# A change to a kernel

A Trainium2 kernel in raw Bass for eight cores. Each change is traced through the code before it is run; then its result is given, and at the end why.

## The inputs

From the reference program:

~~~python
D_MODEL = 1024
BATCH = 8
SEQ = 2048
DEPTH = 2
DEC_BATCH = 128
DEC_SEQ = 1
PAST_LEN = 16384
PAGE_SIZE = 128
N_MIXERS = 2
N_LAYERS_A = (DEPTH + 1) // 2
N_LAYERS_B = DEPTH // 2
D_FF = 2816
CONV_A_WIDTH = 31
CONV_B_WIDTH = 3
RMS_EPS = 1e-6
LN_EPS = 1e-5
FFN_RES_WEIGHT = 0.5
kernel_name = "hybrid_conformer_shortconv_decoder_step"
def setup_inputs(seed: int = 0) -> dict:
    key = jax.random.key(seed)
    ks = iter(jax.random.split(key, 32))
    f32 = jnp.float32
    D = D_MODEL
    def nrm(shape, scale):
        return jax.random.normal(next(ks), shape, f32) * scale
    def gain(shape):
        return 1.0 + 0.02 * jax.random.normal(next(ks), shape, f32)
    return {
        "x_prompt": nrm((BATCH, SEQ, D), 1.0),
        "x_sample": nrm((DEC_BATCH, DEC_SEQ, D), 1.0),
        "state_conv_a": nrm((N_LAYERS_A, DEC_BATCH, CONV_A_WIDTH - 1, D), 1.0),
        "state_conv_b": nrm((N_LAYERS_B, DEC_BATCH, CONV_B_WIDTH - 1, D), 1.0),
        "ffn1_norm": gain((DEPTH, D)),
        "ffn1_w_gate": nrm((DEPTH, D, D_FF), D ** -0.5),
        "ffn1_w_up": nrm((DEPTH, D, D_FF), D ** -0.5),
        "ffn1_w_down": nrm((DEPTH, D_FF, D), D_FF ** -0.5),
        "mix_norm": gain((DEPTH, D)),
        "ffn2_norm": gain((DEPTH, D)),
        "ffn2_w_gate": nrm((DEPTH, D, D_FF), D ** -0.5),
        "ffn2_w_up": nrm((DEPTH, D, D_FF), D ** -0.5),
        "ffn2_w_down": nrm((DEPTH, D_FF, D), D_FF ** -0.5),
        "final_norm": gain((D,)),
        "a_w_pw1": nrm((N_LAYERS_A, D, 2 * D), D ** -0.5),
        "a_b_pw1": nrm((N_LAYERS_A, 2 * D), 0.02),
        "a_w_dw": nrm((N_LAYERS_A, CONV_A_WIDTH, D), CONV_A_WIDTH ** -0.5),
        "a_b_dw": nrm((N_LAYERS_A, D), 0.02),
        "a_ln_g": gain((N_LAYERS_A, D)),
        "a_ln_b": nrm((N_LAYERS_A, D), 0.02),
        "a_w_pw2": nrm((N_LAYERS_A, D, D), D ** -0.5),
        "a_b_pw2": nrm((N_LAYERS_A, D), 0.02),
        "b_w_in": nrm((N_LAYERS_B, D, 3 * D), D ** -0.5),
        "b_w_conv": nrm((N_LAYERS_B, CONV_B_WIDTH, D), CONV_B_WIDTH ** -0.5),
        "b_w_out": nrm((N_LAYERS_B, D, D), D ** -0.5),
    }
~~~

## The kernel

This version passes the check below. Parts that the changes do not touch are left out, as marked.

~~~python
import collections
import contextlib
import numpy as np
import concourse.bass as bass
import concourse.mybir as mybir
from concourse.bass_utils import run_bass_kernel_spmd
F32 = mybir.dt.float32
BF16 = mybir.dt.bfloat16
U8 = mybir.dt.uint8
I16 = mybir.dt.int16
U32 = mybir.dt.uint32
AF = mybir.ActivationFunctionType
ALU = mybir.AluOpType
AX = mybir.AxisListType
NCORES = 8
D = 1024
DFF = 2816
SEQ = 2048
NSAMP = 16
TT = SEQ + NSAMP
KC = 8
CA_W = 31
CB_W = 3
TILES = [(0, 412), (412, 412), (824, 412), (1236, 412), (1648, 416)]
NT = len(TILES)
LASTP = SEQ - TILES[-1][0]
PW2_NEEDS = [(0,), (1,), (2,), (3,), (3, 4)]
CONV_TILES = [(0, 512), (512, 512), (1024, 512), (1536, 512), (2048, 16)]
FFN_GROUPS = [(0, 6), (6, 8), (14, 8)]
RMS_EPS = 1e-6
LN_EPS = 1e-5
C_FFN1N = (0, 8)
C_MIXN = (16, 24)
C_FFN2N = (32, 40)
C_FINN = 48
C_BPW1 = 56
C_BDW = 72
C_LNG = 80
C_LNB = 88
C_BPW2 = 96
C_WDW = 104
C_WCB = 352
C_ID32 = 376
C_EPS_RMS = 408
C_EPS_LN = 409
NCONST = 416
PH = 4
PW = SEQ // PH
JTAPS = [9, 9, 8, 8]
JOFF = [0, 9, 18, 26]
NTAP = 34
VPAD = 8
VW = VPAD + PW
NG = D // 32
DG_SLOTS = 3
NSLOT = 6
SLOT_ELEMS = 2048
HB_W = 2080
O_X = 0
O_XN = O_X + KC * TT * 4
O_HB = O_XN + KC * TT * 2
O_WR = O_HB + KC * HB_W * 2
O_CONST = O_WR + NSLOT * SLOT_ELEMS * 2
O_WQP = O_CONST + NCONST * 4
O_MASK = O_WQP + NG * NTAP * 4
O_ONES = O_MASK + 64
O_ST = O_ONES + 256
O_RS = O_ST + 4096
O_SQ = O_RS + 4096
O_S = O_SQ + 8192
O_CB = O_S
O_DG = O_CB + 16384
O_SM = O_DG + DG_SLOTS * 4 * 9 * 32 * 2
O_VLAST = O_SM
O_VS = O_VLAST + 1024
O_SA = O_VS + 512
O_SO = O_SA + 3840
O_TS = O_SO + 1920
O_CSB = O_TS + 128
O_QS = O_CSB + 512
O_U = O_S
O_T = O_U + 16384
O_SB = O_T + 8192
NPAIR = 2
HALVES = NPAIR
TW = TILES[0][1]
HW = TILES[NT - 1][1] // 2
O_TSUM = O_S
O_TSUM2 = O_TSUM + NPAIR * 4 * 4 * TW * 2
O_WSUM = O_TSUM2 + 3 * 4 * HW * 2
O_WSUM3 = O_WSUM + 4 * 1024
O_ACCB = max(O_SB + 4096, O_QS + 512, O_WSUM3 + 4 * 1024)
ARENA = O_ACCB + 1024
DMA_SCRATCH = 8192
NPLACE = 4
X_PIECES = [4, 2, 2, 1, 1]
SUM_AT = 3
NORMAL_ORDER = [(jj, ti) for jj in range(2) for ti in range(NT)]
FIRST_ORDER = [(0, 0), (0, 1), (1, 0), (1, 1), (0, 2), (1, 2), (0, 3), (1, 3), (0, 4), (1, 4)]
FFN_NORM = [0, 2, 3, 5]
FFN_FIRST_UPDATE = [0, 4, 7, 11]
PW2_UPDATE = 3
BOUT_UPDATE = 10
NORM_AFTER_UPDATE = {2: 1, 3: 2, 6: 3, 9: 4, 10: 5, 13: 6}
NORM_GAIN = [C_FFN1N[0], C_MIXN[0], C_FFN2N[0], C_FFN1N[1], C_MIXN[1], C_FFN2N[1], C_FINN]
FINAL = 6
CONV_ITEMS = [(q, c) for q in range(PH) for c in range(KC)]
NITEM = len(CONV_ITEMS)
class Signal:
    def __init__(self, by, name, step=1):
        self.by = by
        self.name = name
        self.step = step
        self.value = {}
        self.place = {}
    def bind(self, handle, clock):
        self.handle = handle
        self.total = 0
        self.clock = clock
    def up(self, *key):
        self.total += self.step
        self.clock[self.by] = self.clock.get(self.by, 0) + self.step
        assert self.value.setdefault(key, self.total) == self.total, (self.name, key)
        self.place[key] = self.clock[self.by]
        return self.handle, self.step
    def at(self, *key):
        return self, self.value.get(key, self.step), self.place.get(key, self.step)
class Waits:
    def __init__(self):
        self.covered = {}
    def new(self, *marks):
        out = []
        for mark in marks:
            if mark is None:
                continue
            sig, value, place = mark
            if self.covered.get(sig.by, 0) < place:
                self.covered[sig.by] = place
                out.append((sig.handle, value))
        return out
    def must(self, mark):
        sig, value, place = mark
        self.covered[sig.by] = max(self.covered.get(sig.by, 0), place)
        return sig.handle, value
def weight_units():
    def ffn(f):
        for j0, n in FFN_GROUPS:
            for j in range(j0, j0 + n, 2):
                yield f, "gate", j
                yield f, "up", j
            for mp in range(4):
                yield f, "down", j0, mp
    yield from ffn(0)
    for cp in range(4):
        yield "pw1", "a", cp
        yield "pw1", "g", cp
    for mp in range(4):
        yield "pw2", mp
    yield from ffn(1)
    yield from ffn(2)
    for cp in range(4):
        for kind in "chb":
            yield "bin", kind, cp
    for mp in range(4):
        yield "bout", mp
    yield from ffn(3)
UNITS = list(weight_units())
class Order:
    def __init__(self):
        self.use_banks(6)
        self.next_stat = 0
        self.sums_ahead = collections.deque()
        self.sum_place = {}
        self.made = set()
        self.aside = collections.deque()
        self.next_st = 0
        self.later = collections.deque()
        self.sum_bank = {}
    def use_banks(self, n):
        self.banks = collections.deque(range(n))
    def bank(self):
        b = self.banks.popleft()
        self.banks.append(b)
        return b
    def stat(self):
        b = 6 + self.next_stat
        self.next_stat ^= 1
        return b
    def st(self):
        s = self.next_st
        self.next_st ^= 1
        return s
    def queue_norm(self, n, ti, rest=0):
        self.later.append((n, ti, -1))
        for _ in range(rest):
            self.later.append((n, ti, KC))
        for c in range(KC):
            self.later.append((n, ti, c))
    def pump(self, count, hold=False):
        while self.later and count > 0:
            if hold and self.later[0][1] == NT - 1 and self.later[0][2] < 0:
                return
            n, ti, c = self.later.popleft()
            if c < 0:
                self.sum_bank[n, ti] = self.stat()
                if n == FINAL and ti == NT - 1:
                    self.sum_bank[n, ti] = self.bank(), self.sum_bank[n, ti]
                yield "norm_sum", n, ti, self.sum_bank[n, ti]
                yield "norm_root", n, ti, self.sum_bank[n, ti]
                continue
            if c < KC:
                yield "norm_apply", n, ti, c, self.sum_bank[n, ti]
            count -= 1
    def need(self, ti):
        while any(t == ti for (_, t, _) in self.later):
            yield from self.pump(1)
    def whole(self):
        yield from self.ffn(0)
        yield from self.mixer_a()
        yield from self.ffn(1)
        yield from self.ffn(2)
        yield from self.mixer_b()
        yield from self.ffn(3)
        while self.later:
            yield from self.pump(KC)
    def warm(self, n):
        if n:
            yield "warm", n, self.bank()
    def norm_in(self, ti, warm):
        bank = self.stat()
        self.sum_bank[0, ti] = bank
        npiece = KC // X_PIECES[ti]
        for c in range(KC):
            yield "in_sum", ti, c, bank
            if c % npiece == npiece - 1:
                yield from self.warm(warm[c // npiece])
        yield "in_sum_end", ti, bank
        yield "norm_root", 0, ti, bank
        for c in range(KC):
            yield "norm_apply", 0, ti, c, bank
    def products(self, f, j, ti):
        yield from self.need(ti)
        item = f, j, ti, self.bank(), self.bank()
        yield ("products",) + item
        return item
    def gate(self, item):
        yield ("gate",) + item + (self.st(),)
    def pair_done(self, f, j, last):
        yield "refill", (f, "gate", j - j % 2), last
        yield "refill", (f, "up", j - j % 2), last
    def first_group(self):
        yield "in_squares", 0
# ... lines 253 to 262 left out
        order += [(2 * jp + j, ti) for jp in range(3) for ti in (3, 4) for j in range(2)]
        squares = {5: (3, 0), 7: (3, 4), 9: (4, 0), 11: (4, 4)}
        sums = {11: 3, 14: 4}
        for i, (j, ti) in enumerate(order):
            item = yield from self.products(0, j, ti)
# ... lines 268 to 270 left out
            if i == 3:
                yield from self.norm_in(2, (0, 0))
            if i in squares:
                tt, c0 = squares[i]
                for c in range(c0, c0 + 4):
                    yield "square", 0, tt, c
            yield from self.pump(8 if i == 15 else 4)
            if i in sums:
                self.queue_norm(0, sums[i])
            if (j, ti) in ((1, 4), (3, 4), (5, 4)):
                yield from self.pair_done(0, j, ("products", 0, j, ti))
            if (j, ti) == (5, 2):
                self.h_sums(0, 0, 0)
            elif (j, ti) == (5, 3):
                self.h_sums(0, 0, 1)
            if (j, ti) == (1, 4):
                yield from self.next_sums()
            yield from self.spare(2 if ti == 4 and j > 3 else 1)
    def tiled_final_stage(self, kind, upd, key):
        nxt = NORM_AFTER_UPDATE[upd]
        for ti in range(NT):
            for m in range(KC):
                yield (kind,) + key + (m, ti, self.bank())
                yield "square", nxt, ti, m
                yield from self.pump(2 if nxt == FINAL and ti < NT - 1 else 1)
                if nxt != FINAL:
                    if m == SUM_AT and ti > 0:
                        self.queue_norm(nxt, ti - 1)
                elif 0 < ti < NT - 1 and m == 2:
                    self.queue_norm(nxt, ti - 1, 2)
                elif ti == NT - 1 and m == 1:
                    self.queue_norm(nxt, ti - 1, 1)
        self.queue_norm(nxt, NT - 1)
    def plain_pair(self, f, j):
        return j < (6 if f == 0 else 2)
    def plain_last_tile(self, f, j):
        return j < (6 if f == 0 else 4)
    def last_read(self, unit):
        f, kind, j = unit[:3]
        if kind == "down" or self.plain_last_tile(f, j) or j + 2 in (j0 for j0, _ in FFN_GROUPS):
            return 1
        return HALVES
    def start_sums(self, f):
        assert not self.sums_ahead
        self.nsum = 0
        for gi, (j0, n) in enumerate(FFN_GROUPS):
            for j in range(j0, j0 + n, 2):
                if not self.plain_pair(f, j):
                    self.sums_ahead.extend([(f, "gate", j), (f, "up", j)])
            if gi < len(FFN_GROUPS) - 1:
                self.sums_ahead.extend((f, "down", j0, mp) for mp in range(4))
    def next_sums(self, behind=None):
        if self.sums_ahead:
            unit = self.sums_ahead.popleft()
            self.sum_place[unit] = self.nsum % NPLACE
            self.nsum += 1
            yield "weight_sums", unit, self.sum_place[unit], self.nsum == 3, self.last_read(unit), behind
    def x_sums(self, f, gi, p, which):
        for i in which:
            self.aside.append(("x_sum", f, gi, p, i))
    def h_sums(self, f, gi, p):
        for i in (3, 1, 2, 4):
            self.aside.append(("h_sum", f, gi, p, i))
    def spare(self, n):
        for _ in range(n):
            if self.aside:
                self.made.add(self.aside[0])
                yield self.aside.popleft()
    def seven(self, i, unit, banks, gi, p):
        f = unit[0]
        if i in (1, 5, 6, 7, 4):
            kind = "h_sum" if unit[1] == "down" else "x_sum"
            for need in {5: [1], 6: [2], 7: [3], 4: [4]}.get(i, []):
                first = kind == "x_sum" and (need in (1, 3) or p == HALVES)
                assert (kind, f, 0 if first else gi, p, need) in self.made
        yield "seven", i, unit, banks, gi, p, self.sum_place[unit]
    def seven_products(self, f, j, p, release=False):
        gi = sum(j >= j0 for j0, _ in FFN_GROUPS) - 1
        ga, gb, ua, ub, gc, uc = [self.banks.popleft() for _ in range(6)]
        self.banks.extend((gb, ub, ga, gc, ua, uc))
        g = "gate", (ga, gb, gc), f, j, p
        u = "up", (ua, ub, uc), f, j, p
        ug = (f, "gate", j), (ga, gb, gc), gi, p
        uu = (f, "up", j), (ua, ub, uc), gi, p
        key = f, j, p
        hooks = 0 if p == HALVES else 1
        yield from self.seven(1, *ug)
        yield ("first_copy",) + g
        yield from self.seven(2, *ug)
        yield ("sum11",) + g
        yield from self.seven(1, *uu)
        yield ("first_copy",) + u
        yield from self.seven(2, *uu)
        yield ("sum11",) + u
        yield ("quarter", 0, 0, gb, ub, 0) + key
        yield from self.spare(hooks)
        yield from self.seven(6, *ug)
        yield ("second_copy",) + g
        yield from self.seven(5, *ug)
        yield from self.seven(6, *uu)
        yield ("second_copy",) + u
        yield from self.seven(7, *ug)
        yield ("third_copy",) + g
        yield ("sum22",) + g
        yield from self.seven(5, *uu)
        yield from self.seven(7, *uu)
        yield ("third_copy",) + u
        yield ("sum22",) + u
        yield ("quarter", 1, 1, gb, ub, 1) + key
        yield from self.spare(1)
        yield from self.seven(4, *ug)
        yield ("quarter_silu", 1, 0, ga, ua, 0) + key
        yield from self.seven(3, *ug)
        yield ("sum12",) + g
        yield ("quarter_silu", 0, 1, gc, uc, 1) + key
        if release:
            yield from self.next_sums()
        yield from self.seven(4, *uu)
        yield ("quarter_gate", 1, 0, ga, ua, 0) + key
        yield from self.spare(hooks)
        yield from self.seven(3, *uu)
        yield ("sum12",) + u
        yield ("quarter_gate", 0, 1, gc, uc, 1) + key
        yield from self.spare(1)
        if release:
            yield from self.next_sums()
    def seven_downs(self, f, gi, mp):
        a0, b0, a1, b1, c0, c1 = [self.banks.popleft() for _ in range(6)]
        self.banks.extend((b0, b1, c0, a0, c1, a1))
        banks = (a0, b0, c0), (a1, b1, c1)
        unit = f, "down", FFN_GROUPS[gi][0], mp
        last = gi, mp, banks
        for i, p, after in ((1, 0, "clone"), (1, 1, "clone"), (5, 0, "22c"), (2, 0, "11"), (6, 0, "12a"), (5, 1, "22c"), (2, 1, "11"),
                            (6, 1, "12a"), (7, 0, "22a"), (3, 0, "12c"), (7, 1, "22a"), (4, 0, "21"), (3, 1, "12c"), (4, 1, "21")):
            yield from self.seven(i, unit, banks[p], gi, p)
            yield "down_clone" if after == "clone" else "down_add", unit, gi, mp, p, banks[p], after
            if (i, p) in ((6, 1), (4, 1)):
                yield from self.spare(1)
    def ffn(self, f, hold=3):
        rate = 4 if f == 1 else 2
        self.start_sums(f)
        for gi, (j0, n) in enumerate(FFN_GROUPS):
            last = gi == len(FFN_GROUPS) - 1
            if f == 0 and gi == 0:
                yield from self.first_group()
            for j in range(j0, j0 + n, 2):
                if f == 0 and gi == 0:
                    continue
                if j == 0:
                    yield from self.next_sums()
                    yield from self.next_sums()
                    for it, (jj, ti) in enumerate(FIRST_ORDER):
                        item = yield from self.products(f, jj, ti)
                        yield from self.gate(item)
                        yield from self.pump(rate if it < hold else max(rate, 3), hold=it < hold)
                        if it == 3:
                            self.x_sums(f, 0, 0, (3, 1, 2, 4))
                        yield from self.spare(1)
                    yield from self.pair_done(f, j + 1, ("products", f, j + 1, NT - 1))
                    yield from self.next_sums()
                    self.x_sums(f, 0, 1, (3, 1, 2, 4))
                    continue
                turn = not last and j + 2 == j0 + n
                yield from self.seven_products(f, j, 0)
                if turn:
                    self.h_sums(f, gi, 0)
                elif j > 2:
                    yield from self.seven_products(f, j, 1)
                if j == 2:
                    for jj in range(2):
                        item = yield from self.products(f, j + jj, NT - 1)
                        yield from self.gate(item)
                        yield from self.spare(2)
                    self.x_sums(f, 0, HALVES, (3, 1, 2, 4))
                else:
                    yield from self.seven_products(f, j, HALVES, release=not turn)
                if j == 2 or turn:
                    yield from self.seven_products(f, j, 1, release=not turn)
                yield from self.pair_done(f, j, ("seven", (f, "up", j), self.last_read((f, "up", j)), 3))
                if turn:
                    self.h_sums(f, gi, 1)
            if not last:
                def last_tile(ms, n=1):
                    for m in ms:
                        yield "down", f, gi, m, NT - 1, self.bank()
                        yield from self.spare(n)
                yield from last_tile(range(4))
                yield from self.spare(8)
                for _ in range(2):
                    yield from self.next_sums(("h", f, gi))
                for mp in range(4):
                    if f == 0 and gi == 0 and mp in (1, 2):
                        self.x_sums(0, 0, mp - 1, (3, 1))
                    yield from self.seven_downs(f, gi, mp)
                    if mp < 2:
                        yield "refill", (f, "down", j0, mp), ("seven", (f, "down", j0, mp), 1, 4)
                    if mp < 3:
                        yield from self.next_sums()
                self.x_sums(f, gi + 1, 0, (2, 4))
                yield from last_tile(range(4, 6))
                yield "refill", (f, "down", j0, 2), ("down", f, gi, 5, NT - 1)
                yield from last_tile(range(6, 8))
                yield "refill", (f, "down", j0, 3), ("down", f, gi, 7, NT - 1)
                self.x_sums(f, gi + 1, 1, (2, 4))
                yield from self.next_sums(("x", f, gi + 1))
                if f == 0 and gi == 0:
                    self.x_sums(0, 0, HALVES, (3, 1, 2, 4))
            else:
                if f == 0:
                    yield ("taps_load",)
                yield from self.tiled_final_stage("down", FFN_FIRST_UPDATE[f] + gi, (f, gi))
                for mp in range(4):
                    yield "refill", (f, "down", j0, mp), ("down", f, gi, KC - 1, NT - 1)
    def ln_vector(self, q, c):
        i0 = q * KC
        if c == 2:
            yield "z_mean", i0
        elif c == 3:
            yield "z_mean", i0 + 2
            yield "z_root", i0
        elif c == 4:
            yield "z_root", i0 + 2
        elif c in (5, 7):
            yield "z_mean", i0 + (4 if c == 5 else 6)
        elif c in (6, 8):
            yield "z_root", i0 + (4 if c == 6 else 6)
    def ln_scalar(self, q, c):
        if c == 2:
            yield "ln_root", q
        elif c in (3, 4, 6, 8):
            yield "z_silu", q * KC + {3: 0, 4: 2, 6: 4, 8: 6}[c]
    def mixer_a(self):
# ... lines 503 to 507 left out
        for cp in range(4):
            for it, (cc, ti) in enumerate(FIRST_ORDER if cp == 0 else NORMAL_ORDER):
                c = cp * 2 + cc
                yield from self.need(ti)
                yield "pw1", c, ti, self.bank(), self.bank(), self.st()
                yield from self.pump(3, hold=cp == 0 and it < 3)
                if ti == NT - 1:
                    yield "sample_conv", c
# ... lines 516 to 522 left out
        update = None
        for i, (q, c) in enumerate(CONV_ITEMS):
            b = self.bank()
            yield "conv", i, b
            if 3 <= i + 2 < NITEM:
                yield "taps", i + 2
            if update is not None:
                yield update
                update = None
# ... lines 532 to 573 left out
        sums = {(2, 3): 0, (3, 2): 1, (4, 1): 2, (4, 7): 3}
        tail_squares = {3: (0, 1), 4: (2, 3), 5: (4,), 6: (5, 6), 7: (7,)}
        nxt = NORM_AFTER_UPDATE[PW2_UPDATE]
        for ti in range(1, NT):
# ... lines 578 to 595 left out
        for mp in range(4):
            yield "refill", ("pw2", mp), ("pw2", NT - 1, KC - 1)
    def in_proj(self, kind, c, ti):
        yield from self.need(ti)
        b = self.bank()
        yield "in_proj", kind, c, ti, b
        return b
    def y_stage(self, c):
        for ti in range(NT):
            b = yield from self.in_proj("b", c, ti)
            yield "y", c, ti, b
# ... lines 607 to 632 left out
        for mp in range(4):
            yield "refill", ("bout", mp), ("bout", KC - 1, NT - 1)
def ring_slots():
    slots = {u: i for i, u in enumerate(UNITS[:NSLOT])}
    coming = collections.deque(UNITS[NSLOT:])
    follows = {}
    for step in Order().whole():
        if step[0] == "refill" and coming:
            slots[coming[0]] = slots[step[1]]
            follows[step[1]] = coming.popleft()
    assert not coming
    return slots, follows
SLOT, FOLLOWS = ring_slots()
def build_program():
    signals = {}
    emit(bass.Bass("TRN2", target_bir_lowering=False, dynamic_dma_scratch_size=DMA_SCRATCH), signals)
    nc = bass.Bass("TRN2", target_bir_lowering=False, dynamic_dma_scratch_size=DMA_SCRATCH)
    emit(nc, signals)
    return nc
def emit(nc, signals):
    def din(name, shape):
        return nc.dram_tensor(name, list(shape), F32, kind="ExternalInput").ap()
    def dout(name, shape):
        return nc.dram_tensor(name, list(shape), F32, kind="ExternalOutput").ap()
# ... lines 657 to 660 left out
    sB = din("sB", [D, NSAMP * 2])
    w_f1g = din("ffn1_w_gate", [2, D, DFF])
    w_f1u = din("ffn1_w_up", [2, D, DFF])
    w_f1d = din("ffn1_w_down", [2, DFF, D])
    w_f2g = din("ffn2_w_gate", [2, D, DFF])
    w_f2u = din("ffn2_w_up", [2, D, DFF])
    w_f2d = din("ffn2_w_down", [2, DFF, D])
    w_pw1 = din("a_w_pw1", [D, 2 * D])
    w_pw2 = din("a_w_pw2", [D, D])
# ... lines 670 to 676 left out
    vb = nc.dram_tensor("vb", [D, SEQ], BF16, kind="Internal").ap()
# ... lines 678 to 683 left out
    arena = es.enter_context(nc.sbuf_tensor("arena", [128, ARENA], U8))
    psum = es.enter_context(nc.psum_tensor("ps", [128, 8, 512], F32))
    def view(off, shape, dt):
        isz = 4 if dt in (F32, U32) else 2
        n = int(np.prod(shape))
        v = arena[:, off:off + n * isz].bitcast(dt)
        if len(shape) == 2:
            return v.rearrange("p (a b) -> p a b", a=shape[0])
        if len(shape) == 3:
            return v.rearrange("p (a b c) -> p a b c", a=shape[0], b=shape[1])
        return v
    X = view(O_X, [KC, TT], F32)
    XN = view(O_XN, [KC, TT], BF16)
    HB = view(O_HB, [KC, HB_W], BF16)
    WR = view(O_WR, [NSLOT, SLOT_ELEMS], BF16)
    CONST = view(O_CONST, [NCONST], F32)
    ONES = view(O_ONES, [128], BF16)
    ST = view(O_ST, [2, 512], F32)
    RS = view(O_RS, [2, 512], F32)
    SQ = view(O_SQ, [KC, 512], BF16)
    SQF = view(O_SQ, [4, 512], F32)
    TSUM = view(O_TSUM, [NPAIR * 4 * 4, TW], BF16)
    TSUM2 = view(O_TSUM2, [3 * 4, HW], BF16)
    SQA = view(O_HB + 4 * HB_W * 2, [7, 512], F32)
    SQ0 = view(O_CB, [8, 512], F32)
    ACCB0 = view(O_HB + 4 * HB_W * 2 + 14336, [512], BF16)
    ACCB3 = view(O_RS + 3072, [512], BF16)
    ACCB = view(O_ACCB, [512], BF16)
    CB = view(O_CB, [KC, 512], F32)
    WQP = view(O_WQP, [NG, NTAP], U32)
    WQP16 = view(O_WQP, [NG * NTAP, 2], BF16)
    WQF = view(O_DG, [NG * NTAP], F32)
    MASK32 = view(O_MASK, [16], U32)
    MASK16 = view(O_MASK, [32], I16)
    DGW = view(O_DG, [DG_SLOTS * 4, 9, 32], BF16)
    DGW32 = view(O_DG, [DG_SLOTS * 4, 9, 16], U32)
    V4 = view(O_HB, [NG, VW], BF16)
    VST = view(O_CB, [4, SEQ], BF16)
    VLAST = view(O_VLAST, [KC, 8, PH], F32)
    VS = view(O_VS, [KC, NSAMP], F32)
    SA = view(O_SA, [2, NSAMP, 30], F32)
    SO = view(O_SO, [NSAMP, 30], F32)
    TA_S = view(O_TS, [NSAMP], F32)
    TB_S = view(O_TS + 64, [NSAMP], F32)
    CSB = view(O_CSB, [KC, NSAMP], F32)
    CBB_S = view(O_QS, [KC, NSAMP], BF16)
    CQ_S = view(O_QS + 256, [KC, NSAMP], BF16)
    UR = view(O_U, [2, SEQ], F32)
    TR_A = view(O_T, [SEQ], F32)
    US = view(O_SB, [KC, NSAMP], F32)
    TSS = view(O_SB + 512, [KC, NSAMP], F32)
    UBL = view(O_SB + 1024, [KC, 2], F32)
    SBO = view(O_SB + 1088, [KC, NSAMP * 2], F32)
    SBI = view(O_SB + 2112, [KC, NSAMP * 2], F32)
    TAS = view(O_SB + 3136, [NSAMP], F32)
    TBS = view(O_SB + 3200, [NSAMP], F32)
# ... lines 740 to 742 left out
    CBB = XN[:, 0:4, 1536:2048]
    CQ = XN[:, 4:8, 1536:2048]
    MV = view(O_SQ + 4096, [2, 512], F32)
    ID32 = CONST[:, C_ID32:C_ID32 + 32]
    WDW = CONST[:, C_WDW:C_WDW + KC * CA_W].rearrange("p (c k) -> p c k", c=KC)
    WCB = CONST[:, C_WCB:C_WCB + KC * CB_W].rearrange("p (c k) -> p c k", c=KC)
    def weight_sum(place, i, rows=4):
        off = (O_WQP, O_WSUM, O_RS, O_WSUM3)[place] + i * 1024
        return view(off, [rows, 128], BF16)
    def pair_of_tiles(p):
        t0 = TILES[2 * p][0]
        w = pair_width(p)
        return [slice(t0, t0 + w), slice(t0 + w, t0 + 2 * w)]
    def pair_width(p):
        return HW if p == HALVES else TW
    def x_sum(p, i):
        if i == 1:
            return XN[:, 0:4, pair_of_tiles(p)[1]]
        if p == HALVES:
            n = {3: 0, 2: 1, 4: 2}[i] * 4
            return TSUM2[:, n:n + 4, :]
        n = (p * 4 + {3: 0, 2: 1, 4: 2}[i]) * 4
        return TSUM[:, n:n + 4, :]
    def h_sum(p, i, rows):
        if i == 1:
            return HB[:, 0:rows, pair_of_tiles(p)[1]]
        n = (p * 4 + {2: 1, 4: 2, 3: 3}[i]) * 4
        return TSUM[:, n:n + rows, :]
    def ccol(c0, n=1):
        return CONST[:, c0:c0 + n]
    clock = {}
    def signal(by, name, step=1):
        sig = signals.setdefault(name, Signal(by, name, step))
        sig.bind(es.enter_context(nc.semaphore(name)), clock)
        return sig
    def landing(name):
        return signal(name, name, 16)
# ... lines 780 to 794 left out
    sevened = signal("pe", "sevened")
    downed = signal("pe", "downed")
    norm_summed = signal("pe", "norm_summed")
# ... lines 798 to 844 left out
    added = signal("pool", "added")
# ... lines 846 to 849 left out
    def slot_view(u):
        rows = dict(FFN_GROUPS)[u[2]] if len(u) == 4 else KC
        return WR[:, SLOT[u], 0:rows * 256].rearrange("p (a b) -> p a b", a=rows)
    def unit_source(u):
        def columns(w, c0):
            return w[:, c0:c0 + 256].rearrange("(k p) f -> p k f", p=128)
# ... lines 856 to 865 left out
        if u[1] == "up":
            return columns(w_up[u[0]], u[2] * 128)
        r0, rows = u[2], dict(FFN_GROUPS)[u[2]]
        return w_down[u[0]][r0 * 128:(r0 + rows) * 128, u[3] * 256:u[3] * 256 + 256].rearrange("(r p) f -> p r f", p=128)
    def tile_gated(f, j, ti):
        marks = [gated.at(f, j, ti)]
        if ti == NT - 1 and not Order().plain_last_tile(f, j):
            marks.append(gated.at(f, j, 2 * HALVES + 1))
        return marks
    def x_piece(ti, c):
        return x_in[ti, c * X_PIECES[ti] // KC].at(0)
    def x_before(upd, m, ti):
        return updated.at(upd - 1, m, ti) if upd > 0 else x_piece(ti, m)
    def x_of_norm(n, ti, c):
        for upd, after in NORM_AFTER_UPDATE.items():
            if after == n:
                return updated.at(upd, c, ti)
        return x_piece(ti, c)
    def load_x(e, ti):
        t0, w = TILES[ti]
        n = KC // X_PIECES[ti]
        for j in range(X_PIECES[ti]):
            e.dma_start(out=X[:, j * n:(j + 1) * n, t0:t0 + w], in_=xsrc[:, j * n:(j + 1) * n, t0:t0 + w]).then_inc(*x_in[ti, j].up(0))
    def split_norm(n, ti):
        return n == FINAL and ti == NT - 1
    def on_pool(n, ti, c):
        return split_norm(n, ti) and c < 2 or n == FINAL and ti == NT - 2 and c >= KC - 2
    def root_of(n, ti, bank):
        return psum[:, bank, 0:TILES[ti][1]]
    def pool_root(ti):
        return (RS if ti == NT - 1 else ST)[:, 1, 0:TILES[ti][1]]
    def halves(ti):
        h = TILES[ti][1] // 2
        return [slice(0, h), slice(h, 2 * h)]
    def norm_ring(n):
        return {0: SQ0, 2: SQA}.get(n, SQF)
    def norm_acc(n, ti):
        if n == 0 and ti == 3:
            return ACCB3
        if n == 2 and ti % 2 == 0:
            return ACCB0
        return ACCB
    def cslot(i):
        s_ = i % 12
        if s_ < 8:
            return CB[:, s_, :]
        return ST[:, s_ - 8, :] if s_ < 10 else C4[:, s_ - 10, :]
    def cpair(i):
        s_ = i % 12
        if s_ < 8:
            return CB[:, s_:s_ + 2, :]
        return ST if s_ == 8 else C4
    def ln_banks(q):
        return (6, 7) if q % 2 == 0 else (4, 5)
    def t_of(c):
        return TR_A if c < KC - 1 else UR[:, c % 2 ^ 1, :]
    def prompt_part(ti):
        return TILES[ti][1] if ti < NT - 1 else LASTP
    def tensor(e):
        waits = Waits()
        new, must = waits.new, waits.must
        freed = {}
        def group(b, w, terms, done, onto=False):
            for k, (lhs, rhs, marks) in enumerate(terms):
                early = new(*marks)
                for x in early[:-1]:
                    e.wait_ge(*x)
                mm = e.matmul(psum[:, b, 0:w], lhs, rhs, start=(k == 0 and not onto), stop=(k == len(terms) - 1),
                              skip_group_check=onto)
                for x in early[-1:]:
                    mm._wait_ge(*x)
            if done is not None:
                mm.then_inc(*done)
        def xn_terms(unit, half, n, ti, first):
            t0, w = TILES[ti]
            wv = slot_view(unit)
            return [(wv[:, k, half * 128:half * 128 + 128], XN[:, k, t0:t0 + w],
                     (first if k == 0 else []) + [applied.at(n, ti, k)]) for k in range(KC)]
        def unit_mark(unit, half=1):
            if unit in UNITS[0:2] and half == 0:
                return half_in[UNITS.index(unit)].at(0)
            return unit_in[SLOT[unit]].at(unit)
# ... lines 948 to 1145 left out
    def scalar(e):
        waits = Waits()
        new, must = waits.new, waits.must
# ... lines 1149 to 1157 left out
        for what, *a in Order().whole():
# ... lines 1159 to 1206 left out
            elif what == "norm_root":
# ... lines 1208 to 1211 left out
                e.activation(out=RS[:, 0, 0:w], in_=psum[:, bank, 0:w], func=AF.Ln, scale=1.0 / D, bias=ccol(C_EPS_RMS))._wait_ge(
                    *must(norm_summed.at(n, ti) if n or ti > 2 else in_summed.at(ti))).then_inc(*logged.up("rms", n, ti))
                for x in new(x_of_norm(n, ti, KC - 1)):
                    e.wait_ge(*x)
# ... lines 1216 to 1243 left out
            elif what in ("first_copy", "second_copy", "third_copy"):
# ... lines 1245 to 1251 left out
                e.activation(out=SQF[:, row, 0:w], in_=psum[:, ba, 0:w], func=AF.Copy)._wait_ge(
                    *must(sevened.at((f, kind, j), p, i))).then_inc(*copied.up(*q, n))
                copy_read[row] = quarter_summed.at(*q, {1: 11, 2: 12, 3: 22}[n])
            elif what == "down_clone":
                unit, gi, mp, p, (ba, bb, bc), after = a
                e.activation(out=psum[:, bb, 0:TW], in_=psum[:, ba, 0:TW], func=AF.Copy)._wait_ge(
                    *must(sevened.at(unit, p, 1))).then_inc(*cloned.up(unit, p))
            elif what in ("quarter", "quarter_silu"):
                m, n, bg, bu, s, f, j, p = a
# ... lines 1261 to 1352 left out
    def vector(e):
        waits = Waits()
        new, must = waits.new, waits.must
# ... lines 1356 to 1358 left out
        for what, *a in Order().whole():
# ... lines 1360 to 1472 left out
            elif what == "down":
# ... lines 1474 to 1484 left out
                e.scalar_tensor_tensor(out=X[:, m, t0:t0 + w], in0=psum[:, b, 0:w], scalar=0.5, in1=X[:, m, t0:t0 + w],
                                       op0=ALU.mult, op1=ALU.add)._wait_ge(
                    *must(downed.at(f, gi, m, ti))).then_inc(*updated.up(upd, m, ti))
            elif what == "a_start":
                for x in new(downed.at(0, 2, KC - 1, NT - 1)):
# ... lines 1490 to 1506 left out
            elif what == "pw1":
# ... lines 1508 to 1515 left out
                if ti > 0:
                    o = ti * PW - 8 - t0
                    e.scalar_tensor_tensor(out=VLAST[:, c, :, ti - 1], in0=psum[:, ba, o:o + 8], scalar=ccol(C_BPW1 + c),
                                           in1=ST[:, s, o:o + 8], op0=ALU.add, op1=ALU.mult).then_inc(*v_made.up(c, ti, "last"))
                if ti == NT - 1:
                    e.scalar_tensor_tensor(out=VS[:, c, :], in0=psum[:, ba, wp:wp + NSAMP], scalar=ccol(C_BPW1 + c),
# ... lines 1522 to 1555 left out
            elif what == "sample_norm":
                (banks,) = a
                bc = [128, KC, NSAMP]
                e.scalar_tensor_tensor(out=CSB, in0=psum[:, banks[0]:banks[0] + 1, 0:NSAMP].broadcast_to(bc), scalar=-1.0 / D, in1=CSB,
                                       op0=ALU.mult, op1=ALU.add)._wait_ge(*must(rooted.at("ln", "samples"))).then_inc(*sample_normed.up(0))
                e.tensor_tensor(out=CSB, in0=CSB, in1=psum[:, banks[1]:banks[1] + 1, 0:NSAMP].broadcast_to(bc), op=ALU.mult)._wait_ge(
                    *must(sample_normed.at(0))).then_inc(*sample_normed.up(1))
                e.tensor_tensor(out=CSB, in0=CSB, in1=CONST[:, C_LNG:C_LNG + KC].unsqueeze(2).broadcast_to(bc), op=ALU.mult)._wait_ge(
# ... lines 1564 to 1587 left out
            elif what == "short_conv":
                (c,) = a
                u = UR[:, c % 2, :]
                TR = t_of(c)
# ... lines 1592 to 1625 left out
    def gpsimd(e):
        waits = Waits()
        new, must = waits.new, waits.must
# ... lines 1629 to 1633 left out
        def load_unit(u):
            e.dma_start(out=slot_view(u), in_=unit_source(u)).then_inc(*unit_in[SLOT[u]].up(u))
# ... lines 1636 to 1644 left out
        for ti in range(2, NT):
# ... lines 1646 to 1648 left out
        for what, *a in Order().whole():
            if what == "square":
# ... lines 1651 to 1666 left out
                for x in new(squared.at(n, ti, m - 1), squared.at(n, ti, m), added.at(n, ti, m - 1) if m > 1 else tile_added,
                             acc_read.get(own_acc) if last else None):
                    e.wait_ge(*x)
                e.tensor_tensor(out=out[:, 0:w], in0=other[:, 0:w], in1=mine[:, 0:w], op=ALU.add).then_inc(*added.up(n, ti, m))
                if last:
                    tile_added = added.at(n, ti, m)
            elif what == "norm_apply":
# ... lines 1674 to 1680 left out
            elif what == "norm_sum":
                n, ti, bank = a
                acc_read[norm_acc(n, ti) is not ACCB] = norm_summed.at(n, ti)
            elif what == "refill":
                unit, last = a
                if unit in FOLLOWS:
                    for x in new(behind[last[0]].at(*last[1:])):
                        e.wait_ge(*x)
                    load_unit(FOLLOWS[unit])
            elif what == "weight_sums":
# ... lines 1691 to 1698 left out
                if first_there:
                    for x in new(rooted.at("rms", FFN_NORM[f], NT - 1), norm_summed.at(0, 3)):
                        e.wait_ge(*x)
                if behind_sums is not None:
                    for x in new({"h": h_summed, "x": x_summed}[behind_sums[0]].at(*behind_sums[1:], NPAIR - 1, 4)):
                        e.wait_ge(*x)
                for x in new(place_read[place], unit_in[SLOT[unit]].at(unit)):
                    e.wait_ge(*x)
                r = dict(FFN_GROUPS)[j] // 2 if kind == "down" else 4
                wv = slot_view(unit)
                s0, s1, s2, s3 = (weight_sum(place, i, r) for i in range(4))
# ... lines 1710 to 1715 left out
                e.tensor_tensor(out=s3, in0=a12, in1=s1, op=ALU.subtract)._wait_ge(
                    *must(weight_summed.at(unit, 1))).then_inc(*weight_summed.up(unit, 3))
                place_read[place] = sevened.at(unit, last_p, 3)
            elif what == "ln_square":
                (i,) = a
                r = i % 4
                for x in new(evicted.at(i), ln_read[r]):
                    e.wait_ge(*x)
                if i % 2 == 1:
                    e.tensor_tensor(out=CBB[:, r, :], in0=cslot(i - 1), in1=cslot(i), op=ALU.add)
                e.tensor_tensor(out=CQ[:, r, :], in0=cslot(i), in1=cslot(i), op=ALU.mult).then_inc(*ln_squared.up(i))
                ln_read[r] = ln_summed.at(i)
            elif what == "sample_squares":
                for x in new(sample_conved.at(KC - 1, 3)):
                    e.wait_ge(*x)
                e.tensor_copy(out=CBB_S, in_=CSB)
                e.tensor_tensor(out=CQ_S, in0=CSB, in1=CSB, op=ALU.mult).then_inc(*sample_squared.up(0))
    def sync(e):
        waits = Waits()
        new = waits.new
        load_x(e, 0)
        e.dma_start(out=CONST, in_=consts).then_inc(*consts_in.up(0))
        for what, *a in Order().whole():
            if what == "taps_load":
                for x in new(sevened.at((0, "up", DFF // 128 - 2), HALVES, 3)):
                    e.wait_ge(*x)
                e.dma_start(out=WQF, in_=wq).then_inc(*taps_in.up(0))
            elif what == "state_in":
                (c,) = a
                for x in new(sevened.at((0, "up", DFF // 128 - 2), HALVES, 3)):
                    e.wait_ge(*x)
                e.dma_start(out=SA[:, c].rearrange("p s k -> p (s k)"), in_=sA[c * 128:(c + 1) * 128, :]).then_inc(*sa_in[c].up(c))
            elif what == "pw1":
                c, ti, ba, bg, s = a
                if ti == NT - 1:
                    for x in new(v_made.at(c, ti, "tile"), v_zeroed.at(0)):
                        e.wait_ge(*x)
                    e.dma_start(out=vb[c * 128:(c + 1) * 128, :], in_=VST[:, c % 4, :]).then_inc(*relay_out[c].up(0))
            elif what == "sample_conv":
                (c,) = a
                for x in new(state_shifted.at(c, 1)):
                    e.wait_ge(*x)
                e.dma_start(out=nas[c * 128:(c + 1) * 128, :], in_=SO.rearrange("p s k -> p (s k)")).then_inc(*nas_out.up(c))
                if c + 2 < KC:
                    for x in new(state_shifted.at(c, 0)):
                        e.wait_ge(*x)
                    e.dma_start(out=SA[:, c % 2].rearrange("p s k -> p (s k)"), in_=sA[(c + 2) * 128:(c + 3) * 128, :]).then_inc(
                        *sa_in[c % 2].up(c + 2))
            elif what == "relay_in":
                (c,) = a
                vbc = vb[c * 128:(c + 1) * 128, :].rearrange("(g r) (q t) -> q r g t", g=4, q=PH)
# ... lines 1767 to 1770 left out
            elif what == "nap":
                for x in new(v_made.at(KC - 1, NT - 1, "last")):
                    e.wait_ge(*x)
                e.dma_start(out=nap.rearrange("(c p) k -> p c k", p=128),
# ... lines 1775 to 1786 left out
            elif what == "norm_apply":
                n, ti, c, bank = a
                t0, w = TILES[ti]
                if split_norm(n, ti) and c >= KC - 2:
                    for x in new(applied.at(n, ti, c)):
                        e.wait_ge(*x)
                    e.dma_start(out=ydst[:, c, t0:t0 + w], in_=X[:, c, t0:t0 + w]).then_inc(*stored.up("y", ti, c))
                elif n == FINAL and c % 2 == 1 and not (ti == NT - 1 and c in (1, 5)):
                    for x in new((pool_applied if on_pool(n, ti, c) else applied).at(n, ti, c)):
                        e.wait_ge(*x)
# ... lines 1797 to 1809 left out
    def fm(v):
        return np.asarray(v, f).reshape(KC, 128).T
# ... lines 1812 to 1830 left out
def _pack_taps(inp):
    f = np.float32
    wdw = np.asarray(inp["a_w_dw"][0], f)
    out = np.zeros((PH, 32, NG, NTAP), f)
    for p in range(PH):
        for j in range(JTAPS[p]):
            for q in range(PH):
                k = CA_W - 1 - p - PH * j + q
                if 0 <= k < CA_W:
                    out[q, :, :, JOFF[p] + j] = wdw[k].reshape(NG, 32).T
    return out.reshape(128, NG * NTAP)
def _phases(a):
    return a.reshape(SEQ // PH, PH, D).transpose(1, 0, 2).reshape(SEQ, D)
def _times(a):
    return a.reshape(PH, SEQ // PH, D).transpose(1, 0, 2).reshape(SEQ, D)
_NC_CACHE = []
# ... lines 1847 to 1898 left out
~~~

## The check

Each version is built for the chip and then run in the instruction-level simulator with its race detector on. The run must end, and the outputs must be finite and agree with the reference within bounds. A version can fail by a data race, a semaphore race, a deadlock, NaN or inf, wrong values, a read of memory that it has not written, or a refusal by the build. The simulator fills memory that was never written with NaN and refuses most reads of bytes that still belong to an earlier tile.

## Change 1, to the kernel above

~~~diff
--- before.py
+++ after.py
@@ -104,6 +104,7 @@
 NORM_AFTER_UPDATE = {2: 1, 3: 2, 6: 3, 9: 4, 10: 5, 13: 6}
 NORM_GAIN = [C_FFN1N[0], C_MIXN[0], C_FFN2N[0], C_FFN1N[1], C_MIXN[1], C_FFN2N[1], C_FINN]
 FINAL = 6
+PAIRED_END = (0, 1, 2)
 CONV_ITEMS = [(q, c) for q in range(PH) for c in range(KC)]
 NITEM = len(CONV_ITEMS)
 class Signal:
@@ -307,6 +308,8 @@
         return j < (6 if f == 0 else 4)
     def last_read(self, unit):
         f, kind, j = unit[:3]
+        if kind == "down" and j == FFN_GROUPS[-1][0]:
+            return 0
         if kind == "down" or self.plain_last_tile(f, j) or j + 2 in (j0 for j0, _ in FFN_GROUPS):
             return 1
         return HALVES
@@ -317,7 +320,7 @@
             for j in range(j0, j0 + n, 2):
                 if not self.plain_pair(f, j):
                     self.sums_ahead.extend([(f, "gate", j), (f, "up", j)])
-            if gi < len(FFN_GROUPS) - 1:
+            if gi < len(FFN_GROUPS) - 1 or f in PAIRED_END:
                 self.sums_ahead.extend((f, "down", j0, mp) for mp in range(4))
     def next_sums(self, behind=None):
         if self.sums_ahead:
@@ -406,6 +409,38 @@
             yield "down_clone" if after == "clone" else "down_add", unit, gi, mp, p, banks[p], after
             if (i, p) in ((6, 1), (4, 1)):
                 yield from self.spare(1)
+    def paired_final_stage(self, f, gi):
+        upd = FFN_FIRST_UPDATE[f] + gi
+        nxt = NORM_AFTER_UPDATE[upd]
+        sets = [tuple(self.banks.popleft() for _ in range(3)) for _ in range(2)]
+        self.banks.extend(sets[0] + sets[1])
+        def product(i, mp, after):
+            unit = f, "down", FFN_GROUPS[gi][0], mp
+            yield from self.seven(i, unit, sets[mp % 2], gi, 0)
+            yield "down_clone" if after == "clone" else "down_add", unit, gi, mp, 0, sets[mp % 2], after
+        def close(mp):
+            yield from product(4, mp, "21")
+            yield "square", nxt, 0, 2 * mp
+            yield "square", nxt, 0, 2 * mp + 1
+        for mp in range(4):
+            for i, after in ((1, "clone"), (5, "22c"), (6, "12a")):
+                yield from product(i, mp, after)
+            if mp:
+                yield from close(mp - 1)
+            for i, after in ((2, "11"), (3, "12c"), (7, "22a")):
+                yield from product(i, mp, after)
+        yield from close(3)
+        squares = collections.deque((ti, m) for ti in (1, 2) for m in range(KC))
+        sums = {(2, 2): 0, (3, 0): 1, (3, 5): 2, (4, SUM_AT): 3}
+        for ti in range(2, NT):
+            for m in range(KC):
+                yield "down", f, gi, m, ti, self.bank()
+                for t, c in [squares.popleft(), squares.popleft()] if ti == 2 else [(ti, m)]:
+                    yield "square", nxt, t, c
+                yield from self.pump(1)
+                if (ti, m) in sums:
+                    self.queue_norm(nxt, sums[ti, m])
+        self.queue_norm(nxt, NT - 1)
     def ffn(self, f, hold=3):
         rate = 4 if f == 1 else 2
         self.start_sums(f)
@@ -432,6 +467,8 @@
                     continue
                 turn = not last and j + 2 == j0 + n
                 yield from self.seven_products(f, j, 0)
+                if last and f in PAIRED_END and j + 2 == j0 + n:
+                    self.h_sums(f, gi, 0)
                 if turn:
                     self.h_sums(f, gi, 0)
                 elif j > 2:
@@ -478,7 +515,13 @@
             else:
                 if f == 0:
                     yield ("taps_load",)
-                yield from self.tiled_final_stage("down", FFN_FIRST_UPDATE[f] + gi, (f, gi))
+                if f in PAIRED_END:
+                    yield from self.spare(4)
+                    while self.sums_ahead:
+                        yield from self.next_sums()
+                    yield from self.paired_final_stage(f, gi)
+                else:
+                    yield from self.tiled_final_stage("down", FFN_FIRST_UPDATE[f] + gi, (f, gi))
                 for mp in range(4):
                     yield "refill", (f, "down", j0, mp), ("down", f, gi, KC - 1, NT - 1)
     def ln_vector(self, q, c):
~~~

### Trace

1. The hunks, in order.
 - `PAIRED_END = (0, 1, 2)`: ffn 0, 1 and 2 get a new last stage.
 - `last_read` returns 0 for the down units of the last group.
 - `start_sums` also queues the four down units of the last group, which take weight-sum places `nsum % 4`.
 - `paired_final_stage`: six PSUM banks in two sets of three, tiles 0 and 1 through `seven`, tiles 2 to 4 through plain `down`, and a new order of `square` and `norm_sum`. It touches X, SQF and ACCB.
 - `ffn` queues `h_sums(f, 2, 0)` after the p=0 products of j=20 (TSUM, HB).
 - `ffn` calls `spare(4)`, drains `sums_ahead`, then runs the new stage.

2. h_sum space. `h_sum(0, i, 4)` takes TSUM rows 4 to 15 of 412 bf16, which are bytes 3296 to 13184 from O_S. Does `taps_load` write there early? WQF starts at O_DG = O_S + 16384 and is 4352 bytes long, so it lies above. SA starts at O_S + 24832, also above. Only p=0 is paired, so the p=1 half is free once its x sums are read. The wait `sevened.at((0, "up", DFF // 128 - 2), HALVES, 3)` comes after the p=1 products of j=20 in PE order, and the Trainium skill's TensorE page says matmuls complete in program order. This closes.

3. Are the h sums made before `seven` asserts them? The entries `("h_sum", f, 2, 0, i)` follow the p=0 products. The p=1 call with hooks=1 runs four `spare(1)`, the HALVES call two more, then `spare(4)`. The order 3, 1, 2, 4 lets sum 3 read HB tile 1 before sum 1 rewrites it in place, and on the PE tiles 0 and 1 are then consumed only by `seven`. The key matches the assert, because `first` is false for h_sum.

4. Weight sums. The last group's units are g14, u14, g16, u16, g18, u18, g20, u20, d0 to d3. The releases at j=18 and j=20 take d0, d1 and d2, d3, the pairs that the earlier releases lead up to. With six slots d0 and d1 follow g16 and u16, and d2 and d3 follow g18 and u18; those refills precede the releases, so the pool does not wait on a load it has yet to issue. Four down units fit four places.

5. `place_read[place] = sevened.at(unit, last_p, 3)` names product 3, but the new order runs `(2, 3, 7)`, so 7 comes after 3. Can a place be rewritten under product 7? No further sums are made inside the stage. The next ffn's sums come after `refill`, where the pool waits on `("down", f, gi, KC - 1, NT - 1)`, a later PE event. So this stays ordered. Place 2 lies in RS; the first `norm_root` there waits for `norm_summed`, which follows all the sevens on the PE.

6. Product order. The old order put 2 before 6 and 22a before 12c; the new one puts 6 before 2, and 12c before 22a. Product 6 accumulates in bank a, which the ACT clone reads, if the step names mean what they suggest. Whether its emission waits for `cloned`, and whether 12c waits for 12a on X, lies in left-out lines of `tensor` and `vector`. That remains open and is not counted.

7. Banks. Set 0 serves mp 0 and 2. `close(0)` runs in the mp=1 trip, before product 1 of mp=2, so the last add of mp=0 is traced before the set is taken again. The plain downs reuse sets[0] first, after close(3). The waits behind `freed` are left out; the trace order itself is consistent.

8. Norm accumulators. The new stage serves nxt = `NORM_AFTER_UPDATE[2]`, `[6]`, `[9]`, which is 1, 3, 4. `norm_acc` gives ACCB3 only for n=0 with ti=3, ACCB0 only for n=2 with even ti, and otherwise ACCB. So all tiles of norms 1, 3 and 4 share one 1024-byte ACCB. The pool's adds run along the squares of a tile; the last add also waits on `acc_read.get(own_acc) if last else None`, and `acc_read` is set only when the pool's walk meets `norm_sum`. Question: is `norm_sum` of a tile always traced before the last square of the next tile?

9. The old stage first. Tile ti−1 is queued at m = SUM_AT = 3 of tile ti, its `norm_sum` comes out of the pump at m=4, and square (ti, 7) comes at m=7. The last add then finds `norm_summed.at(nxt, ti - 1)`. The answer there is yes.

10. The new stage, run by hand for f=0, nxt=1. Squares (0, 0) to (0, 7) come in the four closes, so ACCB receives tile 0's sum. At ti=2:
 - m=0: squares (1,0), (1,1); m=1: (1,2), (1,3);
 - m=2: (1,4), (1,5), then pump with an empty queue, then `queue_norm(1, 0)`, since (2, 2) maps to 0;
 - m=3: the down, then squares (1,6), (1,7), and only then `pump(1)`, which yields `norm_sum` for tile 0 and one apply.
 So the last square of tile 1 precedes `norm_sum` of tile 0 by one step.

11. At square (1,7) the pool therefore holds in `acc_read[False]` an older norm's mark (or none). Its other waits, `squared.at(1, 1, 6)`, `squared.at(1, 1, 7)` and `added.at(1, 1, 6)`, come from the chain that made tile 1. Nothing names the PE's read of ACCB for tile 0, which is issued after down (2, 3). The pool may overwrite ACCB before or during that read.

12. Tile 2 is worse. Its squares (2,0) to (2,7) fill m=4 to 7 of ti=2. The queue gives apply 0 at (2,3), 4 at (2,7), 5 at (3,0) where tile 1 is queued, 6 at (3,1), 7 at (3,2), and `norm_sum` of tile 1 only at (3,3). The last add of tile 2 is traced at (2,7), four downs earlier. Its wait names tile 0's read at most.

13. Could a left-out line close it? Pool lines 1651 to 1666 choose `own_acc`, `out` and `last`. But the printed recording, `acc_read[norm_acc(n, ti) is not ACCB] = norm_summed.at(n, ti)`, knows one ACCB and one alternative, and the printed `norm_acc` gives these norms only ACCB. Its ACCB0 for even tiles of norm 2 and ACCB3 for one tile of norm 0 are second buffers for other norms. The mark for tile 0 does not exist in the pool's walk at (1,7), so no wait on it can be emitted there from that dictionary.

14. Later tiles. Tile 3's last square is at (3,7). `norm_sum` 1 is at (3,3), but tile 2 is queued at (3,5) behind tile 1's applies and comes out at about (4,3), again too late. The pattern recurs for f=1 and f=2.

15. Weighing. The sums, places and ring hold on the printed lines. The product order is an open possibility. The ACCB overwrite follows on every build: a pool write and a PE read of the same bytes with no semaphore between them. Wrong norms would follow as well, but the race detector should meet the unordered pair first, in ffn 0's last stage. Forecast: a data race on ACCB.

Verdict before the run: it fails with a data race (chance of passing: 5 in 100).

### Result

The version failed with a data race.

~~~text
RaceCondition: Single-core race (core 0)
WRITE(arena) without proper synchronization with prior op READ(arena) which is PE instruction #2528, but this WRITE is only synchronized with PE instructions through #2495.
Prior Instruction I-2665 :  PE Matmult wait:S[added]>=21 out=[dt.float32@ps_set+3584:[[4096, 128], [1, 412]]] in=[dt.bfloat16@arena_set+109600:[[110112, 128], [1, 412]], dt.bfloat16@arena_set+81504:[[110112, 128], [1, 128]]] start_tensor_calc=True stop_tensor_calc=True tile_size=(128, 128) tile_position=(0, 0)  update:S[norm_summed]++1
Current Instruction I-21200 :  PL TensorTensor out=[dt.bfloat16@arena_set+109600:[[110112, 128], [1, 412]]] in=[dt.float32@arena_set+42864:[[55056, 128], [1, 412]], dt.float32@arena_set+43376:[[55056, 128], [1, 412]]] op=AluOpType.add  update:S[added]++1
~~~

## Trying a fix

Steps 10 and 11 found this: I-2665, PE #2528, is `norm_sum` of norm 1 tile 0 reading `ACCB` at 109600; I-21200 is the pool's last add of tile 1. Coverage ends at #2495, before the four eight-matmul downs preceding #2528. Each `norm_sum` must precede the next tile's last square.

~~~diff
--- before.py
+++ after.py
@@ -432,5 +432,5 @@
         yield from close(3)
         squares = collections.deque((ti, m) for ti in (1, 2) for m in range(KC))
-        sums = {(2, 2): 0, (3, 0): 1, (3, 5): 2, (4, SUM_AT): 3}
+        sums = {(2, 0): 0, (2, 3): 1, (3, 0): 2, (4, SUM_AT): 3}
         for ti in range(2, NT):
             for m in range(KC):
@@ -438,5 +438,5 @@
                 for t, c in [squares.popleft(), squares.popleft()] if ti == 2 else [(ti, m)]:
                     yield "square", nxt, t, c
-                yield from self.pump(1)
+                yield from self.pump(2 if ti == 2 else 1)
                 if (ti, m) in sums:
                     self.queue_norm(nxt, sums[ti, m])
~~~

The sums of tiles 0 to 3 now come at (2,1), (2,5), (3,2) and (4,4); the next tiles' last squares come at (2,3), (2,7), (3,7) and (4,7). Each pool add therefore finds its mark. No memory is added, and the queue left at the end is as in the old stage. The risk is a hidden fault in left-out waits or in ffn 1 and 2; the first stage's paired products ran before the message. Chance of passing: 82 in 100.

The patched version gave wrong values.

~~~text
output 0 (8, 2048, 1024): relative error 4.269e-02 (under 2e-2 is asked for); farthest at (3, 1016, 122): 1.879101037979126 for 1.0466207265853882
output 1 (128, 1, 1024): relative error 5.502e-03 (under 2e-2 is asked for); farthest at (45, 0, 1004): -2.6137282848358154 for -2.638650417327881
output 2 (1, 8, 30, 1024): relative error 3.889e-03 (under 2e-2 is asked for); farthest at (0, 0, 12, 871): -0.13024309277534485 for -0.14586399495601654
output 3 (1, 128, 30, 1024): relative error 3.703e-04 (under 2e-2 is asked for); farthest at (0, 18, 29, 541): 1.2892814874649048 for 1.2775859832763672
output 4 (1, 8, 2, 1024): relative error 7.854e-03 (under 2e-2 is asked for); farthest at (0, 5, 0, 202): 5.879668712615967 for 5.937444686889648
output 5 (1, 128, 2, 1024): relative error 4.705e-03 (under 2e-2 is asked for); farthest at (0, 15, 1, 779): 4.121771812438965 for 4.069751739501953
~~~

### A second try, on top of the first

The run shows the first fault gone: no race is reported, and a second fault shows. The worst element of output 0, time 1016 channel 122, is position 254 in phase order: tile 0, row block 0, past column 208. The last products before `paired_final_stage` are `HALVES`, `HW` = 208 wide, in all six banks. `down_clone` writes 412 columns into bank b by ScalarE, and a product likely accumulates there without a start. The Trainium skill's PSUM page says such writes set no written-bits and clear bits mean overwrite, so product 1 is lost beyond column 208. Earlier groups run p=1 products last. A repair that keeps the clone as the seed must give both b banks 412-wide bits; two tile 2 downs do so without moving `HALVES`, whose marks guard printed DMAs.

~~~diff
--- before.py
+++ after.py
@@ -413,5 +413,8 @@
         upd = FFN_FIRST_UPDATE[f] + gi
         nxt = NORM_AFTER_UPDATE[upd]
-        sets = [tuple(self.banks.popleft() for _ in range(3)) for _ in range(2)]
+        for m in range(2):
+            yield "down", f, gi, m, 2, self.bank()
+        a0, c0, a1, c1, b0, b1 = [self.banks.popleft() for _ in range(6)]
+        sets = [(a0, b0, c0), (a1, b1, c1)]
         self.banks.extend(sets[0] + sets[1])
         def product(i, mp, after):
@@ -435,5 +438,6 @@
         for ti in range(2, NT):
             for m in range(KC):
-                yield "down", f, gi, m, ti, self.bank()
+                if ti > 2 or m > 1:
+                    yield "down", f, gi, m, ti, self.bank()
                 for t, c in [squares.popleft(), squares.popleft()] if ti == 2 else [(ti, m)]:
                     yield "square", nxt, t, c
~~~

The two plain downs start fresh groups of 412 columns, and their banks stand last in the queue, where `b0` and `b1` take them. No later product starts in those banks during the stage, so the bits last for all four pairs. Each down still occurs once, before its square. The risk is a left-out wait that assumes the old order, notably for the clone's bank after a plain down; `seven_downs` already follows downs in that way. Chance of passing: 87 in 100.

The patched version passed the check.

The pass fits the reading that the b banks lacked written-bits past column 208, and both faults are gone. That product 2 adds in bank b, and that no paired product starts there, were inferred past left-out lines. "No later product starts in those banks during the stage" is too wide: the plain downs after `close(3)` take all six banks in turn and start there, but no clone follows them in the stage. "Earlier groups run p=1 products last" is false of ffn 0's first group, which runs plain `products`. The patches pump two entries per down through most of tile 2 and trace two tile 2 downs before the pairs; the patched version was not run on a chip.

## Why change 1 failed

Two rules decide the case. The first is in the code: through `acc_read` the Pool can wait only on a mark that its walk has already recorded, and `acc_read` gets one only at `norm_sum`. Before change 1, for norms 1, 3 and 4, `norm_sum` of tile ti−1 came at m=4, before the last add at m=7. The Trainium skill's overview calls unsynchronised access to the same memory a real hazard, so a chip could sum the wrong tile; not run.

The second is the written-bit rule named in the second try: only TensorE changes the bits, and a start clears the whole bank's bits on the 32-partition quadrants that the matmul writes, while the matmul sets those of its own columns. A cloned seed therefore survives an accumulating product only where the bank's matmuls since its last start have covered its columns. Before change 1 the last group of every ffn used plain downs and cloned nothing, and in earlier groups the clones followed products at least as wide as the clone.

The trace in hindsight. The forecast of a data race on `ACCB` was right. Steps 8 to 13 decided it, with the order at (2,3) in step 10.

Step 4 is false: "The releases at j=18 and j=20 take d0, d1 and d2, d3". Counted for f=1 and f=2, j=18 takes u20 and d0, j=20 takes d1 and d2, and d3 falls to `while self.sums_ahead`. Its conclusion about refills still holds.

Step 15's "Wrong norms would follow as well" is shown by no run: the wrong values after the first try are laid to the written-bits, and they ended with a patch that left the norms' order alone.

Step 7 checked the banks by trace order only. It did not ask how wide the last matmul in each bank had been, and so the second fault went unseen.

Step 6 rested on left-out lines. The patched version keeps that product order and passes, which settles the order for the simulator. Step 13 inferred past left-out Pool lines, and the message bears it out.

To carry over. When a change reorders the producers of a shared accumulator, list for each tile the step of its last write and the step that records the previous tile's read mark; a wait taken from that record cannot name a mark that is recorded later in the walk. When a PSUM bank is seeded by another engine, check also how many columns the bank's matmuls have covered since its last start.
